# A change to a kernel

A Trainium2 kernel in Tile. Each change is traced through the code before it is run; then its result is given, and at the end why.

## The inputs

From the reference program:

~~~python
D_MODEL = 1024
BATCH = 1
SEQ = 256
DEPTH = 2
GRID_W = 64
CTX_LEN = 256
N_BRANCH = 3
MLA_HEADS = 8
MLA_Q_RANK = 384
MLA_KV_RANK = 256
MLA_NOPE = 64
MLA_ROPE = 32
MLA_V = 64
DIFF_HEADS = 4
DIFF_QK = 64
DIFF_V = 128
RET_HEADS = 4
RET_K = 64
RET_V = 128
RET_CHUNK = 128
BRANCH_W = 512
D_FF = 2816
N_MOD = 9
ROPE_BASE = 10000.0
Q_BLOCK = 128
EPS = 1e-6
PROJ_SIZES = (MLA_Q_RANK, MLA_KV_RANK, MLA_ROPE,
              DIFF_HEADS * 2 * DIFF_QK, DIFF_HEADS * 2 * DIFF_QK, DIFF_HEADS * DIFF_V,
              RET_HEADS * RET_K, RET_HEADS * RET_K, RET_HEADS * RET_V, RET_HEADS * RET_V,
              N_BRANCH * D_MODEL)
PROJ_DIM = sum(PROJ_SIZES)
kernel_name = 'hybrid_mla_diff_retention_trunk'
_drawn_inputs = setup_inputs
def setup_inputs(seed: int = 0) -> dict:
    key = jax.random.key(seed)
    ks = jax.random.split(key, 26)
    f32 = jnp.float32
    d, nl = D_MODEL, DEPTH
    def nrm(i, shape, scale):
        return jax.random.normal(ks[i], shape, f32) * scale
    def gain(i, shape):
        return 1.0 + 0.02 * jax.random.normal(ks[i], shape, f32)
    base_decay = jnp.log(-jnp.log1p(-jnp.exp2(-5.0 - jnp.arange(RET_HEADS, dtype=f32))))
    return {
        'x': nrm(0, (BATCH, SEQ, d), 1.0),
        'c': nrm(1, (BATCH, d), 1.0),
        'ctx': nrm(2, (BATCH, CTX_LEN, d), 1.0),
        'c_ctx': nrm(3, (d,), 1.0),
        'ada_w': nrm(4, (nl, d, N_MOD * d), 0.5 * d ** -0.5),
        'ada_b': nrm(5, (nl, N_MOD * d), 0.02),
        'norm_gain': gain(6, (nl, 3, d)),
        'ffn1_w1': nrm(7, (nl, d, D_FF), d ** -0.5),
        'ffn1_w3': nrm(8, (nl, d, D_FF), d ** -0.5),
        'ffn1_w2': nrm(9, (nl, D_FF, d), D_FF ** -0.5),
        'ffn2_w1': nrm(10, (nl, d, D_FF), d ** -0.5),
        'ffn2_w3': nrm(11, (nl, d, D_FF), d ** -0.5),
        'ffn2_w2': nrm(12, (nl, D_FF, d), D_FF ** -0.5),
        'w_in': nrm(13, (nl, d, PROJ_DIM), d ** -0.5),
        'mla_q_norm': gain(14, (nl, MLA_Q_RANK)),
        'mla_w_qb': nrm(15, (nl, MLA_Q_RANK, MLA_HEADS * (MLA_NOPE + MLA_ROPE)), MLA_Q_RANK ** -0.5),
        'mla_kv_norm': gain(16, (nl, MLA_KV_RANK)),
        'mla_w_kvb': nrm(17, (nl, MLA_KV_RANK, MLA_HEADS * (MLA_NOPE + MLA_V)), MLA_KV_RANK ** -0.5),
        'diff_lambda': nrm(18, (nl, 4, DIFF_QK), 0.1),
        'diff_norm': gain(19, (nl, DIFF_V)),
        'ret_decay': base_decay + 0.05 * jax.random.normal(ks[20], (nl, 2, RET_HEADS), f32),
        'ret_norm': gain(21, (nl, RET_V)),
        'w_branch': nrm(22, (nl, N_BRANCH, BRANCH_W, d), BRANCH_W ** -0.5),
        'w_out': nrm(23, (nl, d, d), d ** -0.5),
        'final_norm': gain(24, (d,)),
    }
def setup_inputs(seed=0):
    import zlib
    import numpy as np
    out = dict(_drawn_inputs(seed))
    spreads = {}
    factors = {'norm_gain': 5.802,
     'mla_q_norm': 8.0,
     'mla_kv_norm': 8.0,
     'diff_norm': 54.358,
     'ret_norm': 8.0,
     'final_norm': 8.084}
    for name, (base, spread) in spreads.items():
        noise = np.random.default_rng([zlib.crc32(name.encode()), seed]).standard_normal(out[name].shape)
        drawn = base * np.exp(spread * noise) if base else spread * noise
        out[name] = jnp.asarray(drawn.astype(out[name].dtype))
    for name, factor in factors.items():
        out[name] = (out[name] * factor).astype(out[name].dtype)
    return out
~~~

## The kernel

This version passes the check below. Parts that the changes do not touch are left out, as marked.

~~~python
import heapq
import math
from collections import deque
from contextlib import ExitStack
import numpy as np
import concourse.bacc as bacc
import concourse.bass as bass
import concourse.tile as tile
from concourse import bass_utils, mybir
F32 = mybir.dt.float32
F32R = mybir.dt.float32r
BF16 = mybir.dt.bfloat16
# ... lines 13 to 17 left out
KD = 8
SEQ = 256
CTX = 256
T = SEQ + CTX
DEPTH = 2
DFF = 2816
NFF = DFF // 128
FF_GROUPS = ((0, 8), (8, 15), (15, 22))
NMOD = 9
EPS = 1e-6
GRID_W = 64
ROPE_BASE = 10000.0
BW = 512
GAP_DIFF = 900
GAP_RET = 4000
GAP_MLA = 700
LAG = (1300, 5500)
HX = slice(0, SEQ)
HC = slice(SEQ, T)
SM_GAIN = 0
SM_ADAB = 24
SM_QN = SM_ADAB + 72
SM_KVN = SM_QN + 3
SM_DN = SM_KVN + 2
SM_RN = SM_DN + 1
SM_DEC = SM_RN + 1
SM_LAM = SM_DEC + 8
SM_FIN = SM_LAM + 256
# ... lines 46 to 54 stand in the diff
            "gg": ("c", 3, T), "PT": ("c", 3, T), "junk": ("c", 3, T), "P": ("p", 4, T), "acc": ("acc", 2, T), "tail": ("b", 2, T),
            "kctx": ("kc", 1, T), "krope": ("kc", 1, T), "diag": ("diag", 2, 128), "zr": ("d", 2, SEQ),
            "kd": ("d", 2, SEQ), "rt": ("e", 2, SEQ), "state": ("e", 2, SEQ),
            "lamj": ("diag", 2, 128)}
    def __init__(self, ctx, tc, a):
        self.tc, self.nc, self.a = tc, tc.nc, a
        mk = lambda name, bufs, **kw: ctx.enter_context(tc.tile_pool(name=name, bufs=bufs, **kw))
        self.cp = mk("cp", 1)
        self.hp = mk("hp", KD)
        self.qkv = mk("qkv", 16)
        self.xp = mk("xp", KD)
        self.rawp = mk("rawp", 4)
        self.wp = mk("wp", 4)
# ... lines 68 to 72 left out
        self.ps_o = mk("ps_o", 1, space=bass.MemoryType.PSUM)
        self.dp = mk("dp", 2, space=bass.MemoryType.DRAM)
        self.clock = {"pe": 0.0, "dve": 0.0, "act": 0.0}
# ... lines 76 to 78 left out
        self.fillq = deque()
        self.adaq = iter(())
        self.owed = 0.0
    def tick(self, ns):
        self.clock["pe"] += ns
        if self.busy:
            return
        while self.events and self.events[0][0] <= self.clock["pe"]:
            self.fire()
    def fire(self):
        t, _, fn = heapq.heappop(self.events)
# ... lines 90 to 93 left out
    def at(self, t, fn):
        heapq.heappush(self.events, (max(t, self.clock["pe"]), self.seq, fn))
        self.seq += 1
    def est(self, eng, ns, after):
        self.clock[eng] = max(self.clock[eng], after) + ns * 1.2 + 60
        return self.clock[eng]
# ... lines 100 to 114 left out
    def until(self, cond):
        while not cond():
            if not self.advance():
                raise RuntimeError("nothing left to do")
    def until_t(self, t):
        while self.clock["pe"] < t:
            if not (self.events and self.events[0][0] <= t) and not self.fillq:
                self.clock["pe"] = t
                return
            self.advance()
# ... lines 125 to 127 left out
    def gap(self, ns):
        t = self.clock["pe"] + ns
        while self.clock["pe"] < t and self.fill_step():
            pass
    def pair(self, name, dt=F32R, pool=None):
        return (pool or self.qkv).tile([128, 2, T], dt, tag="pair", name=name)
    def mm_bank(self):
        return self.ps_mm.tile([128, T], F32, tag="mm", name="mm")
    def s_bank(self):
        return self.ps_s.tile([128, T], F32, tag="s", name="s")
    def t_bank(self):
        return self.ps_t.tile([128, T], F32, tag="t", name="t")
    def o_bank(self):
        return self.ps_o.tile([128, T], F32, tag="o", name="o")
    def tmp(self, name, dt=F32):
        tag, bufs, w = self.TAGS[name]
        return self.tp.tile([128, w * (2 if dt == BF16 else 1)], dt, tag=tag, name=name, bufs=bufs)
    def small(self, w, tag, bufs=3):
        return self.sp.tile([128, w], F32, tag=tag, name=tag, bufs=bufs)
    def unit(self, src, n=1024, big=False):
        nc = self.nc
        raw = self.rawp.tile([128, 1024], F32, tag="raw", name="raw")
        nc.sync.dma_start(raw[:, :n], src)
        if big:
            hi, lo = (self.qkv.tile([128, 1024], F32R, tag="pair", name="wx") for _ in range(2))
        else:
            hi, lo = (self.wp.tile([128, 1024], F32R, tag=g, name=g) for g in ("whi", "wlo"))
        nc.scalar.copy(hi[:, :n], raw[:, :n])
        nc.vector.tensor_tensor(out=lo[:, :n], in0=raw[:, :n], in1=hi[:, :n].bitcast(F32), op=ALU.subtract)
        return hi, lo
    def mm(self, out, lhsT, rhs, start=True, stop=True):
        self.nc.tensor.matmul(out, lhsT=lhsT, rhs=rhs, start=start, stop=stop)
        return max(214.0, out.shape[-1] * 1.67)
# ... lines 161 to 166 left out
    def gemm(self, out, w, acts, cols, m=128, off=0):
        hi, lo = w
        nk = len(acts)
        c = 0.0
        for k, p in enumerate(acts):
            ws = slice(off + k * m, off + (k + 1) * m)
            c += self.mm3(out[:, cols], hi[:, ws], lo[:, ws], p[:, 0, cols], p[:, 1, cols], k == 0, k == nk - 1)
            if k % 2 == 1 or k == nk - 1:
                self.tick(c)
                c = 0.0
                yield
    def run(self, g):
        for _ in g:
            pass
    def consts(self):
        nc, a, cp = self.nc, self.a, self.cp
        cb = cp.tile([128, CB_W], F32, name="cb")
        self.cb = cb
        self.crow = [self.qkv.tile([128, 1024], F32, tag="pair", name="cond") for _ in range(2)]
# ... lines 186 to 197 stand in the diff
        self.gs = [cp.tile([128, 2, 3, KD], F32, name=f"gs{l}") for l in range(DEPTH)]
    def load_x(self):
        self.xT = []
        for k in range(KD):
# ... lines 202 to 207 stand in the diff
        for l in range(1, DEPTH):
            nc.sync.dma_start(self.sm[l], a["smalls"][l])
    def cond(self):
        nc = self.nc
        out = self.crow
        self.crow = None
        if out is None:
            out = []
            for s in range(2):
                t = self.qkv.tile([128, 1024], F32, tag="pair", name="cond")
# ... lines 218 to 227 left out
        self.araw = [self.qkv.tile([128, 1024], F32, tag="pair", name="araw") for _ in range(2)]
# ... lines 229 to 234 left out
    def ada(self, l, mods, cond):
        nc, a = self.nc, self.a
        M, sm = self.mods[l], self.sm[l]
# ... lines 238 to 264 left out
    def sumsq(self, acc, chunk, cols, first, tail=None):
        nc = self.nc
        if tail is not None:
            nc.scalar.activation(tail[:, cols], chunk[:, cols], AF.Square)
        elif first:
            nc.scalar.activation(acc[:, cols], chunk[:, cols], AF.Square)
        else:
            sq = self.tmp("sq")
            nc.scalar.activation(sq[:, cols], chunk[:, cols], AF.Square)
            nc.vector.tensor_tensor(out=acc[:, cols], in0=acc[:, cols], in1=sq[:, cols], op=ALU.add)
# ... lines 275 to 281 left out
    def norm_chain(self, acc, nfeat, cols, apply, lag=1300, tail=None):
        nc = self.nc
        n = (cols.stop - cols.start) // 128
        def sums():
            st = self.t_bank()
# ... lines 287 to 300 left out
        def bcast(dg):
            R = self.t_bank()
# ... lines 303 to 305 left out
            self.tick(c)
            apply(R)
        self.at(self.clock["pe"] + lag, sums)
    def modulate(self, out, chunk, R, gs, sh, cols):
        nc = self.nc
        n = cols.stop - cols.start
        t = self.tmp("mod")
        nc.vector.scalar_tensor_tensor(out=t[:, :n], in0=chunk[:, cols], scalar=gs, in1=R[:, :n],
                                       op0=ALU.mult, op1=ALU.mult)
        hi, lo = out[:, 0, cols], out[:, 1, cols]
        if sh is None:
# ... lines 317 to 323 stand in the diff
        nc = self.nc
        hi, lo = out[:, 0, cols], out[:, 1, cols]
        nc.scalar.copy(hi, src[:, cols])
        nc.vector.tensor_tensor(out=lo, in0=src[:, cols], in1=hi.bitcast(F32), op=ALU.subtract)
    def start_norm(self, l, j, acc, s, cols, tail):
        if s == 0:
            self.hn = [self.pair("h", pool=self.hp) for _ in range(KD)]
            self.hready = set()
        def apply(R):
            for k in range(KD):
# ... lines 334 to 337 left out
    def out_phase(self, getw, acts, l, gm, halves, acc, after, pre):
        nc = self.nc
        cols = slice(halves[0][1].start, halves[-1][1].stop)
        ns = 3 if len(halves) == 2 and after else 0
        tail = self.tmp("tail") if acc is not None else None
# ... lines 343 to 347 left out
        for c in range(KD - ns):
            w = getw(c)
            ps = self.mm_bank()
# ... lines 351 to 357 left out
        if ns:
            last = range(KD - ns, KD)
# ... lines 360 to 390 left out
    def ffn(self, l, i, halves, first, acc, after, pre, begun=None):
        nc, a = self.nc, self.a
        cols = slice(halves[0][1].start, halves[-1][1].stop)
# ... lines 394 to 412 left out
        for gi, (f0, f1) in enumerate(FF_GROUPS):
            gts = start
            start = []
            for f in range(f0 + len(gts), f1):
# ... lines 417 to 419 left out
                self.run(self.gemm(pa, wa, h, cols))
                self.run(self.gemm(pb, wb, h, cols))
                gts.append(self.ff_evac(pa, pb, cols))
                self.hook(2)
            ng = f1 - f0
            w2 = a["w2a"][l, i] if gi == 0 else a["w2b"][l, i, gi - 1]
            end = gi == len(FF_GROUPS) - 1
            self.out_phase(lambda c: self.unit(w2[c], ng * 128), gts, l, gm, halves,
                           acc if end else None, after if end else None, pre if end else None)
    def startup(self):
# ... lines 430 to 451 stand in the diff
        def ada(k):
            raw = self.rawp.tile([128, 1024], F32, tag="raw", name="raw")
            nc.sync.dma_start(raw, a["ada0"][k])
            raw1 = self.qkv.tile([128, 1024], F32, tag="pair", name="raw1")
            nc.sync.dma_start(raw1, a["ada"][0, 1, k])
            w = self.unit(a["wst"][k], 768)
            for j in range(KD):
                self.mm(mp[:, 2 * k:2 * k + 2], raw[:, j * 128:(j + 1) * 128], self.ct[:, j, :], j == 0, j == KD - 1)
            nc.vector.tensor_scalar(out=M[:, :, 0, k], in0=mp[:, 2 * k:2 * k + 2],
                                    scalar1=sm[:, SM_ADAB + k:SM_ADAB + k + 1], scalar2=None, op0=ALU.add)
# ... lines 462 to 466 left out
        for k in range(KD):
            for s, cols in ((0, HX), (1, HC)):
                self.modulate(h[k], self.xT[k], R[:, cols], self.gs[0][:, s, 0, k:k + 1], M[:, s, 0, k:k + 1], cols)
            nxt = ada(k + 1) if k + 1 < KD else None
# ... lines 471 to 476 left out
    def ret_tables(self, l):
        nc = self.nc
        sm = self.sm[l]
# ... lines 480 to 492 left out
    def ret_masks(self):
        nc, a = self.nc, self.a
        M = [self.pair("mask", F32) for _ in range(2)]
        rf, rb = (self.rawp.tile([128, 1024], F32, tag="raw", name="rel") for _ in range(2))
# ... lines 497 to 507 left out
    def lam(self, l, linit):
# ... lines 509 to 518 left out
        n = self.small(1, "neglam", 2)
        nc.vector.tensor_tensor(out=n, in0=e[:, 1:2], in1=e[:, 0:1], op=ALU.subtract)
        nc.vector.tensor_scalar_add(n, n, -linit)
        g = self.small(2, "pgain", 2)
        nc.vector.tensor_scalar_mul(g[:, 0:1], self.sm[l][:, SM_DN:SM_DN + 1], 1.0 - linit)
        nc.vector.tensor_scalar_mul(g[:, 1:2], self.sm[l][:, SM_RN:SM_RN + 1], 0.5)
        self.neglam, self.pgain = n, g
    def rope(self, dst, ps, rows, first, rot, cos, sin, ncols, extra=None):
        nc = self.nc
        r = slice(0, rows)
# ... lines 529 to 536 stand in the diff
            rp = self.t_bank()
            self.tick(self.mm(rp[r, HX], self.cb[r, rot:rot + rows], z[r]))
            t = self.tmp("rt")
            nc.vector.tensor_tensor(out=t[f], in0=rp[f, HX], in1=self.cb[f, sin:sin + SEQ], op=ALU.mult)
            nc.vector.tensor_tensor(out=z[f], in0=z[f], in1=self.cb[f, cos:cos + SEQ], op=ALU.mult)
            nc.vector.tensor_tensor(out=dst[f, HX], in0=z[f], in1=t[f], op=ALU.add)
            if extra is not None:
                extra()
        self.at(self.clock["pe"] + 1200, turn)
    def fm_proj(self, l, u, h, ncols):
        w = self.unit(self.a["win"][l, u])
        ps = self.mm_bank()
        yield from self.gemm(ps, w, h, slice(0, ncols))
        return ps
    def v_proj(self, l, j, h, halves, first=None):
# ... lines 552 to 555 left out
        for s, hc in halves:
# ... lines 557 to 560 left out
            for u in range(4):
                if first is not None:
                    hi, lo = first[u]
                else:
                    hi, lo = self.unit(self.a["wv"][l, j, u])
# ... lines 566 to 579 left out
    def diff_proj(self, l, h, nq):
        self.dqk = []
        for hd in range(4):
            qk = self.pair("dqk", F32)
# ... lines 584 to 587 left out
    def ret_proj(self, l, h, nq):
# ... lines 589 to 607 left out
        for c in range(2):
            g = self.pair("rg", F32)
            for i in range(2):
                ps = yield from self.fm_proj(l, FM_RET_G + 2 * c + i, h, nq)
                th = self.tmp("th")
# ... lines 613 to 616 left out
    def softmax(self, S, nk, scale, P, s):
        nc = self.nc
        w = nk * 128
        m = self.small(1, "m", 4)
        nc.vector.reduce_max(m, S[:, :w], axis=AX.X)
        nm = self.small(1, "nm", 4)
        nc.vector.tensor_scalar_mul(nm, m, -scale)
        nc.scalar.activation(P[:, :w], S[:, :w], AF.Exp, scale=scale, bias=nm, accum_out=s)
        d = self.est("dve", 150 + 1.0 * w, self.clock["pe"])
        return self.est("act", 200 + 0.83 * w, d)
    def transp(self, P, nk, eng):
        nc = self.nc
        pt = self.t_bank()
        w = nk * 128
        for b in range(nk):
            nc.tensor.transpose(pt[:, b * 128:(b + 1) * 128], P[:, b * 128:(b + 1) * 128], self.ident)
        self.tick(nk * 118)
        sb = self.tmp("PT")
        if eng == 0:
            nc.scalar.copy(sb[:, :w], pt[:, :w])
            t = self.est("act", 100 + 0.83 * w, self.clock["pe"])
        else:
            nc.vector.tensor_copy(sb[:, :w], pt[:, :w])
            t = self.est("dve", 100 + 1.0 * w, self.clock["pe"])
        return sb, t
    def back(self, src, nqb):
        nc = self.nc
        yt = self.t_bank()
        for b in range(nqb):
            nc.tensor.transpose(yt[:, b * 128:(b + 1) * 128], src[:, b * 128:(b + 1) * 128], self.ident)
        self.tick(nqb * 118)
        return yt
    def row_norm(self, on, ss, nqb):
        nc = self.nc
        r = self.rstd(ss[:, :nqb], nqb, 1.0 / 128, "rr4")
        o3 = on[:, :nqb * 128].rearrange("p (q f) -> p q f", f=128)
        nc.vector.tensor_tensor(out=o3, in0=o3,
                                in1=r[:, :nqb].rearrange("p (q f) -> p q f", f=1).to_broadcast([128, nqb, 128]),
                                op=ALU.mult)
    def diff_attn(self, l, nqb, gap):
        nc = self.nc
        scale = 64 ** -0.5
# ... lines 659 to 676 stand in the diff
            nc.vector.reciprocal(rc, s)
            c = self.small(1, "c")
            nc.vector.scalar_tensor_tensor(out=c, in0=s[:, 0:1], scalar=rc[:, 1:2], in1=self.neglam,
                                           op0=ALU.mult, op1=ALU.mult)
            nc.vector.scalar_tensor_tensor(out=P[0][:, :w], in0=P[1][:, :w], scalar=c, in1=P[0][:, :w],
                                           op0=ALU.mult, op1=ALU.add)
            ta = self.est("dve", 300 + 1.1 * w, t)
            def tr():
                pt, t = self.transp(P[0], nk, 0)
                left[0] -= 1
                self.at(t, lambda: pv(pt))
            def pv(pt):
                o = self.o_bank()
                c = 0.0
                for b in range(nk):
                    kb = k0 // 128 + b
# ... lines 693 to 695 left out
                qs = slice(qb * 128, (qb + 1) * 128)
# ... lines 697 to 699 left out
                on, ss = st["on"], st["ss"]
# ... lines 701 to 704 left out
                if qb == nqb - 1:
                    self.row_norm(on, ss, nqb)
                    t = self.est("dve", 900, t + 1300)
                    self.at(t, lambda: fin(on))
            def fin(on):
                w = nqb * 128
                yt = self.back(on, nqb)
                yp = self.pair("y")
                hi, lo = yp[:, 0, :w], yp[:, 1, :w]
                nc.scalar.activation(hi, yt[:, :w], AF.Copy, scale=self.pgain[:, 0:1])
                nc.vector.scalar_tensor_tensor(out=lo, in0=yt[:, :w], scalar=self.pgain[:, 0:1], in1=hi.bitcast(F32),
# ... lines 716 to 721 stand in the diff
                self.until(lambda: left[0] < 2)
# ... lines 723 to 728 stand in the diff
        return y
    def ret_attn(self, l, nqb, gap):
        nc = self.nc
        y = [None] * 4
        kcv = self.kctx.rearrange("p (b f) -> p b f", b=2)
        left = [0]
        def unit(hd):
            c, half = hd // 2, 64 * (hd % 2)
            r = slice(half, half + 64)
            qk = self.rqk[c]
# ... lines 739 to 747 left out
            for st in range(nqb // 2):
                t0 = st * SEQ
                S = self.s_bank()
# ... lines 751 to 758 left out
            ta = t
# ... lines 760 to 800 left out
            def fin(on):
                yt = self.back(on, nqb)
                yf = self.tmp("gg")
                nc.vector.scalar_tensor_tensor(out=yf[:, :w], in0=yt[:, :w], scalar=self.pgain[:, 1:2],
                                               in1=self.rg[c][:, hd % 2, :w], op0=ALU.mult, op1=ALU.mult)
                yp = self.pair("y")
                self.split(yp, yf, slice(0, w))
                y[hd] = yp
                left[0] -= 1
            self.at(ta, inner)
        for hd in range(4):
# ... lines 812 to 818 left out
    def mla_proj(self, l, h, nq):
        nc, a = self.nc, self.a
        sm = self.sm[l]
        self.pn = [None, None]
        for j, (base, n, nch, gcol) in enumerate(((FM_P1, T, 2, SM_KVN), (FM_P0, nq, 3, SM_QN))):
            acc = self.tmp("acc")
            raws = []
            for i in range(nch):
                ps = yield from self.fm_proj(l, base + i, h, n)
# ... lines 828 to 833 left out
            def apply(R, j=j, raws=raws, n=n, gcol=gcol):
                pn = [self.pair("pn") for _ in raws]
# ... lines 836 to 840 left out
        ps = self.mm_bank()
        yield from self.gemm(ps[0:96, :], w, h, slice(0, T), m=96)
        self.krope = kr = self.tmp("krope")
        self.rope(kr, ps, 96, 64, CB_RM, CB_MC, CB_MS, T)
    def mla_v(self, l):
        nc = self.nc
        hi, lo = self.unit(self.a["wkvv"][l])
        p1 = self.pn[0]
        self.mv = [self.pair("mv", F32) for _ in range(2)]
        for tb in range(4):
            ps = self.mm_bank()
            t = slice(tb * 128, (tb + 1) * 128)
            c = 0.0
            for k in range(2):
                ws = slice(k * BW, (k + 1) * BW)
                c += self.mm3(ps, p1[k][:, 0, t], p1[k][:, 1, t], hi[:, ws], lo[:, ws], k == 0, k == 1)
            self.tick(c)
            if tb % 2:
# ... lines 859 to 943 stand in the diff
    def merge(self, l, br, y, h, nq, first, last):
        nc, a = self.nc, self.a
        cols = slice(0, nq)
        if first:
            self.acc = [None] * KD
        if last:
            self.hacc = []
        for c in range(KD):
            wg = self.unit(a["win"][l, FM_GATE + br * KD + c])
            if c % 2 == 0:
                wy = self.unit(a["wbr"][l, br, c // 2])
            pg = self.mm_bank()
            yield from self.gemm(pg, wg, h, cols)
            th = self.tmp("th")
            nc.scalar.activation(th[:, cols], pg[:, cols], AF.Tanh, scale=0.5)
            py = self.mm_bank()
            yield from self.gemm(py, wy, y, cols, off=(c % 2) * 512)
            if first:
                self.acc[c] = self.xp.tile([128, T], F32, tag="x", name="acc")
                nc.vector.scalar_tensor_tensor(out=self.acc[c][:, cols], in0=th[:, cols], scalar=1.0, in1=py[:, cols],
                                               op0=ALU.add, op1=ALU.mult)
            else:
                t = self.tmp("gg")
                nc.vector.scalar_tensor_tensor(out=t[:, cols], in0=th[:, cols], scalar=1.0, in1=py[:, cols],
                                               op0=ALU.add, op1=ALU.mult)
                nc.vector.tensor_tensor(out=self.acc[c][:, cols], in0=self.acc[c][:, cols], in1=t[:, cols], op=ALU.add)
            if last:
                hp = self.pair("hacc")
                self.split(hp, self.acc[c], cols)
                self.hacc.append(hp)
    def mixer(self, l, nq, first, spill, acc, after, pre):
        nc, a = self.nc, self.a
        nqb = nq // 128
        halves = ((0, HX), (1, HC))
        self.dv = self.v_proj(l, 0, None, halves, first)
# ... lines 979 to 989 stand in the diff
        self.ret_masks()
        self.fillq.append(self.merge(l, 1, ydiff, h, nq, True, False))
        self.gap(5000)
        yret = self.ret_attn(l, nqb, GAP_RET)
        self.mqk = {}
        self.run(self.mla_proj(l, h, nq))
        self.until(lambda: self.pn[1] is not None)
        self.drain(True)
        self.mla_v(l)
        self.fillq.append(self.merge(l, 2, yret, h, nq, False, False))
        ymla = self.mla_attn(l, nq, nqb, GAP_MLA)
        self.drain(True)
        self.run(self.merge(l, 0, ymla, h, nq, False, True))
        self.xT = []
        for k in range(KD):
            t = self.xp.tile([128, T], F32, tag="x", name="x")
            nc.gpsimd.dma_start(t[:, 0:nq], spill[k][:, 0:nq])
            self.xT.append(t)
        self.out_phase(lambda c: self.unit(a["wout"][l, c]), self.hacc, l, 5, halves if nq == T else halves[:1],
                       acc, after, pre)
    def build(self):
        nc, a = self.nc, self.a
        both = ((0, HX), (1, HC))
        self.consts()
# ... lines 1014 to 1017 left out
        first = None
        for l in range(DEPTH):
            last = l == DEPTH - 1
            halves = both[:1] if last else both
            acc = self.tmp("acc")
            nxt, pre = self.first_units([a["wv"][l, 0, u] for u in range(4)])
# ... lines 1024 to 1027 left out
            first, pre = self.first_units(self.ff_units(l, 1))
# ... lines 1029 to 1032 left out
            acc = self.tmp("acc")
            nxt, pre = (None, None) if last else self.first_units(self.ff_units(l + 1, 0))
            if last:
                done = []
                def fin(R):
                    for k in range(KD):
                        if k % 2 == 0:
                            o2 = self.qkv.tile([128, 2, SEQ], F32, tag="pair", name="fin")
                        o = o2[:, k % 2, :]
                        nc.vector.scalar_tensor_tensor(out=o, in0=self.xT[k][:, HX],
                                                       scalar=self.sm[0][:, SM_FIN + k:SM_FIN + k + 1],
                                                       in1=R[:, HX], op0=ALU.mult, op1=ALU.mult)
                        if k % 2:
                            nc.sync.dma_start(a["out"][:, k - 1:k + 1, :], o2)
                self.ffn(l, 1, halves, first, acc, lambda s, hc, tail: self.norm_chain(acc, D, HX, fin, 1300, tail),
                         lambda i: None)
                self.drain()
            else:
                self.ffn(l, 1, halves, first, acc, lambda *v: self.start_norm(l + 1, 0, acc, *v), pre)
                first = nxt
def _consts():
# ... lines 1054 to 1060 stand in the diff
            for i in range(h):
                cb[s + i + h, base + s + i] = -1.0
# ... lines 1063 to 1069 stand in the diff
        inv = (f(ROPE_BASE) ** (-np.arange(0, d, 2, dtype=f) / f(d))).astype(f)
        ang = (pos.astype(f)[:, None] * inv[None, :]).astype(f)
        c, s = np.cos(ang).T, np.sin(ang).T
        return np.concatenate([c, c]), np.concatenate([s, s])
    for j in range(4):
        c, s = table(32, row if j % 2 == 0 else col)
        cb[32 * j:32 * j + 32, CB_DC:CB_DC + SEQ] = c
        cb[32 * j:32 * j + 32, CB_DS:CB_DS + SEQ] = s
    for j in range(2):
# ... lines 1079 to 1089 stand in the diff
    cb[:, CB_POS + 4:CB_POS + 6] = SEQ - pos
    cb[:, CB_POS + 6:CB_POS + 8] = pos
    j = (np.arange(2)[None, :, None] * 128 + np.arange(128)[:, None, None]).astype(f)
    i = np.arange(SEQ, dtype=f)[None, None, :]
    rel = np.zeros((2, 128, 2, 512), f)
    rel[0, :, 0] = np.maximum(i - j, 0).reshape(128, 512)
    rel[0, :, 1] = (0.125 * (i >= j)).reshape(128, 512)
    rel[1, :, 0] = np.maximum(j - i, 0).reshape(128, 512)
    rel[1, :, 1] = (0.125 * (j >= i)).reshape(128, 512)
    return cb, rel.reshape(2, 128, 1024)
def _cols(w, n):
    k, m = w.shape[-2] // 128, w.shape[-1] // n
    lead = w.shape[:-2]
    w = w.reshape(lead + (k, 128, m, n))
    nl = len(lead)
    return np.ascontiguousarray(w.transpose(tuple(range(nl)) + (nl + 2, nl + 1, nl, nl + 3))).reshape(lead + (m, 128, k * n))
def _fm(v):
    return np.ascontiguousarray(np.swapaxes(v.reshape(v.shape[:-1] + (v.shape[-1] // 128, 128)), -1, -2))
def _layout(i):
    L = DEPTH
# ... lines 1110 to 1122 left out
    g["w2a"] = _cols(w2[:, :, :1024], 128)
    g["w2b"] = np.stack([_cols(w2[:, :, 1024:1920], 128), _cols(w2[:, :, 1920:], 128)], 2)
# ... lines 1125 to 1127 left out
    g["win"] = _cols(np.concatenate([p[3], p[4], p[6], p[7], p[9], p[0], p[1], p[10]], 2), 128)
    z = np.zeros((L, D, 64), w.dtype)
    g["wkr"] = _cols(np.concatenate([z, p[2]], 2), 96)[:, 0]
    v = np.stack([p[5], p[8]], 1)
    g["wv"] = np.ascontiguousarray(v.reshape(L, 2, 4, 2, 128, 512).transpose(0, 1, 2, 4, 3, 5)).reshape(L, 2, 4, 128, 1024)
# ... lines 1133 to 1142 stand in the diff
    g["wout"] = _cols(i["w_out"], 128)
    sm = []
    for l in range(L):
        rep = lambda v: np.repeat(np.asarray(v).reshape(1, -1), 128, 0)
        sm.append(np.concatenate([
# ... lines 1148 to 1151 left out
    g["smalls"] = np.ascontiguousarray(np.stack(sm))
# ... lines 1153 to 1172 left out
~~~

## The check

Each version is built for the chip and then run in the instruction-level simulator with its race detector on. The run must end, and the outputs must be finite and agree with the reference within bounds. A version can fail by a data race, a semaphore race, a deadlock, NaN or inf, wrong values, a read of memory that it has not written, or a refusal by the build. The simulator fills memory that was never written with NaN and refuses most reads of bytes that still belong to an earlier tile. Tile gives a tile its slot at its first write; tiles of one tag take their slots in the order in which the code first writes them, while other ready work may be reordered; a deadlock over slots is found when the kernel is built.

## Change 1, to the kernel above

~~~diff
--- before.py
+++ after.py
@@ -46,9 +46,9 @@
 SM_W = SM_FIN + 8
 FM_DIFF_Q, FM_DIFF_K, FM_RET_Q, FM_RET_K, FM_RET_G, FM_P0, FM_P1, FM_GATE = 0, 4, 8, 10, 12, 16, 19, 21
 N_FM = 45
-CB_ID, CB_ONE, CB_RD, CB_RR, CB_RM = 0, 128, 256, 384, 512
-CB_DC, CB_DS, CB_RC, CB_RS, CB_MC, CB_MS = (640 + 256 * i for i in range(6))
-CB_POS = 640 + 256 * 6
+CB_ID, CB_RD, CB_RR, CB_RM = 0, 128, 256, 384
+CB_DC, CB_DS, CB_RC, CB_RS, CB_MC, CB_MS = (512 + 256 * i for i in range(6))
+CB_POS = 512 + 256 * 6
 CB_W = CB_POS + 8
 class Builder:
     TAGS = {"sq": ("a", 2, T), "mod": ("a", 2, T), "silu": ("b", 2, T), "th": ("b", 2, T), "on": ("b", 2, T),
@@ -186,12 +186,11 @@
         for s in range(2):
             nc.scalar.dma_start(self.crow[s][0:1, :], a["cvec"][s])
         self.ident = cb[:, CB_ID:CB_ID + 128]
-        self.ones = cb[:, CB_ONE:CB_ONE + 128]
+        self.ones = cp.tile([128, 128], F32, name="ones")
+        nc.vector.memset(self.ones, 1.0)
         self.ct = cp.tile([128, KD, 2], F32, name="ct")
         nc.scalar.dma_start(self.ct, a["ct"])
         self.sm = [cp.tile([128, SM_W], F32, name=f"sm{l}") for l in range(DEPTH)]
-        nc.scalar.dma_start(self.sm[0], a["smalls"][0])
-        nc.scalar.dma_start(cb[:, 0:CB_RD], a["consts"][:, 0:CB_RD])
         self.neghalf = cp.tile([128, 4], F32, name="neghalf")
         nc.gpsimd.memset(self.neghalf, -0.5)
         self.mods = [cp.tile([128, 2, NMOD, KD], F32, name=f"mods{l}") for l in range(DEPTH)]
@@ -202,6 +201,8 @@
             t = self.xp.tile([128, T], F32, tag="x", name="x")
             self.nc.sync.dma_start(t, self.a["xc"][k])
             self.xT.append(t)
+        self.nc.sync.dma_start(self.cb[:, 0:CB_RD], self.a["consts"][:, 0:CB_RD])
+        self.nc.sync.dma_start(self.sm[0], self.a["smalls"][0])
     def late_consts(self):
         nc, a = self.nc, self.a
         nc.sync.dma_start(self.cb[:, CB_RD:], a["consts"][:, CB_RD:])
@@ -317,7 +318,7 @@
             nc.scalar.copy(hi, t[:, :n])
             nc.vector.tensor_tensor(out=lo, in0=t[:, :n], in1=hi.bitcast(F32), op=ALU.subtract)
         else:
-            nc.scalar.activation(hi, t[:, :n], AF.Identity, bias=sh)
+            self.last_act = nc.scalar.activation(hi, t[:, :n], AF.Identity, bias=sh).ins
             nc.vector.scalar_tensor_tensor(out=lo, in0=t[:, :n], scalar=sh, in1=hi.bitcast(F32),
                                            op0=ALU.add, op1=ALU.subtract)
     def split(self, out, src, cols):
@@ -430,22 +431,27 @@
         nc, a = self.nc, self.a
         l = 0
         M, sm = self.mods[0], self.sm[0]
+        warm = self.t_bank()
+        for _ in range(12):
+            self.mm(warm[:, 0:128], self.ones, self.ones)
         nc.scalar.activation(self.ct, self.ct, AF.Silu)
-        acc = self.tmp("acc")
+        cond = self.cond()
+        acc, tail = self.tmp("acc"), self.tmp("tail")
         for k in range(KD):
-            self.sumsq(acc, self.xT[k], slice(0, T), k == 0)
+            self.sumsq(acc, self.xT[k], slice(0, T), k == 0, tail if k == KD - 1 else None)
         ab1 = self.small(KD, "ab1", 1)
         nc.vector.tensor_scalar_add(ab1, sm[:, SM_ADAB + KD:SM_ADAB + 2 * KD], 1.0)
         st = self.t_bank()
         for b in range(4):
-            self.mm(st[:, b:b + 1], acc[:, b * 128:(b + 1) * 128], self.ones[:, 0:1])
+            ts = slice(b * 128, (b + 1) * 128)
+            self.mm(st[:, b:b + 1], acc[:, ts], self.ones[:, 0:1], True, False)
+            self.mm(st[:, b:b + 1], tail[:, ts], self.ones[:, 0:1], False, True)
         r = self.rstd(st[:, :4], 4, 1.0 / D, "rstd")
         R = self.t_bank()
         for b in range(4):
             d = self.tmp("diag")
             nc.vector.tensor_scalar_mul(d, self.ident, r[:, b:b + 1])
             self.mm(R[:, b * 128:(b + 1) * 128], self.ones, d)
-        cond = self.cond()
         mp = self.t_bank()
         self.hn = h = [self.pair("h", pool=self.hp) for _ in range(KD)]
         banks = [self.mm_bank(), self.s_bank(), self.mm_bank(), self.s_bank(), self.mm_bank(), self.o_bank()]
@@ -529,8 +535,6 @@
         f = slice(first, rows)
         z = self.tmp("zr")
         nc.scalar.copy(z[r], ps[r, HX])
-        if first:
-            nc.vector.tensor_copy(dst[0:first, HX], ps[0:first, HX])
         if ncols > SEQ:
             nc.scalar.copy(dst[r, HC], ps[r, HC])
         def turn():
@@ -659,18 +663,36 @@
         y = [None] * 4
         left = [0]
         sfree = [0.0]
+        nq = nqb * 128
+        lo, up = slice(0, 64), slice(64, 128)
+        stacks = {}
+        def prep(hd):
+            qk = self.dqk[hd]
+            q, k = qk[:, 0, 0:nq], qk[:, 1, :]
+            qs = self.pair("qs")
+            ks = [self.xp.tile([128, T], F32R, tag="x", name="ks") for _ in range(3)]
+            for i, (a, b) in enumerate(((lo, up), (up, lo))):
+                nc.scalar.copy(qs[a, i, 0:nq], q[a])
+                nc.vector.tensor_tensor(out=qs[b, i, 0:nq], in0=q[a], in1=qs[a, i, 0:nq].bitcast(F32), op=ALU.subtract)
+                nc.scalar.copy(ks[i][a], k[a])
+                nc.gpsimd.tensor_copy(out=ks[i][b], in_=k[a])
+                nc.vector.tensor_tensor(out=ks[2][a], in0=k[a], in1=ks[i][a].bitcast(F32), op=ALU.subtract)
+            self.est("dve", 2400, self.clock["pe"])
+            self.est("act", 2100, self.clock["pe"])
+            stacks[hd] = (qs, ks)
         def unit(hd, qb, st):
             k0 = 0 if qb < 2 else SEQ
             nk = (T - k0) // 128
             w = nk * 128
-            qk = self.dqk[hd]
+            qs, ks = stacks[hd]
             S = [self.s_bank(), self.s_bank()]
             P = [self.tmp("P"), self.tmp("P")]
             s = self.small(2, "ds", 4)
-            for i in range(2):
-                r = slice(64 * i, 64 * i + 64)
-                c = self.mm(S[i][:, :w], qk[r, 0, qb * 128:(qb + 1) * 128], qk[r, 1, k0:T])
-                self.clock["pe"] += c
+            for i, r in enumerate((lo, up)):
+                t = slice(qb * 128, (qb + 1) * 128)
+                nc.tensor.matmul(S[i][:, :w], lhsT=qs[:, i, t], rhs=ks[i][:, k0:T], start=True, stop=False)
+                nc.tensor.matmul(S[i][:, :w], lhsT=qs[r, i, t], rhs=ks[2][r, k0:T], start=False, stop=True)
+                self.clock["pe"] += 2 * w * 0.422
                 t = self.softmax(S[i], nk, scale, P[i], s[:, i:i + 1])
             sfree[0] = t
             rc = self.small(2, "rc")
@@ -716,6 +738,8 @@
                                                op0=ALU.mult, op1=ALU.subtract)
                 y[hd] = yp
             self.at(ta, tr)
+        prep(0)
+        self.gap(3000)
         for hd in range(4):
             st = {}
             for qb in range(nqb):
@@ -723,6 +747,8 @@
                 self.until_t(sfree[0] - 1200)
                 left[0] += 1
                 unit(hd, qb, st)
+                if qb == 0 and hd < 3:
+                    prep(hd + 1)
                 self.tick(0)
                 self.gap(gap)
         self.until(lambda: all(v is not None for v in y))
@@ -859,85 +885,101 @@
                 nc.scalar.copy(self.mv[tb // 2][:, tb % 2, :], ps)
             else:
                 nc.vector.tensor_copy(self.mv[tb // 2][:, tb % 2, :], ps)
+    def mla_rope(self, l, nq):
+        self.qrope = self.pair("qrope", F32)
+        for c in range(2):
+            w = self.unit(self.a["wqr"][l, c], 384)
+            ps = self.mm_bank()
+            yield from self.gemm(ps, w, self.pn[1], slice(0, nq))
+            self.rope(self.qrope[:, c, :], ps, 128, 0, CB_RM, CB_MC, CB_MS, nq)
     def mla_heads(self, l, nq, pr):
         nc, a = self.nc, self.a
-        wq = self.unit(a["wqb"][l, pr], 576)
-        wk = self.unit(a["wkk"][l, pr], 256)
-        kp = self.mm_bank()
-        yield from self.gemm(kp, wk, self.pn[0], slice(0, T))
-        for i in range(2):
-            qk = self.pair("mqk", F32)
-            nc.scalar.copy(qk[0:64, 1, :], kp[64 * i:64 * i + 64, :])
-            nc.gpsimd.tensor_copy(out=qk[64:96, 1, :], in_=self.krope[64:96, :])
+        w = self.unit(a["wqk"][l, pr], 640)
+        qk = [self.pair("mqk", F32) for _ in range(2)]
+        for j, (act, off, n) in enumerate(((self.pn[0], 384, T), (self.pn[1], 0, nq))):
             ps = self.mm_bank()
-            yield from self.gemm(ps[0:96, :], wq, self.pn[1], slice(0, nq), m=96, off=288 * i)
-            def done(hd=2 * pr + i, qk=qk):
-                self.mqk[hd] = qk
-            self.rope(qk[:, 0, :], ps, 96, 64, CB_RM, CB_MC, CB_MS, nq, done)
+            yield from self.gemm(ps, w, act, slice(0, n), off=off)
+            for i in range(2):
+                t = qk[i][:, 1 - j, 0:n]
+                hd = 2 * pr + i
+                if (i + j) % 2:
+                    nc.vector.tensor_copy(t[0:64], ps[64 * i:64 * i + 64, 0:n])
+                else:
+                    nc.scalar.copy(t[0:64], ps[64 * i:64 * i + 64, 0:n])
+                r = (hd % 4) * 32
+                src = self.qrope[r:r + 32, hd // 4, 0:n] if j else self.krope[64:96, 0:n]
+                nc.gpsimd.tensor_copy(out=t[64:96], in_=src)
+        def done():
+            self.mqk[pr] = qk
+        self.at(self.clock["pe"] + 2500, done)
     def mla_attn(self, l, nq, nqb, gap):
         nc = self.nc
         scale = 96 ** -0.5
         y = [None] * 4
         left = [0]
-        sfree = deque([0.0, 0.0])
-        def unit(hd, qb, st):
+        sfree = [0.0]
+        def unit(pr, qb, st):
             k0 = 0 if qb < 2 else SEQ
             nk = (T - k0) // 128
             w = nk * 128
-            qk = self.mqk[hd]
-            S = self.s_bank()
-            self.clock["pe"] += self.mm(S[:, :w], qk[0:96, 0, qb * 128:(qb + 1) * 128], qk[0:96, 1, k0:T])
-            P = self.tmp("P")
-            s = self.small(1, "msum", 6)
-            t = self.softmax(S, nk, scale, P, s)
-            sfree.append(t)
-            rc = self.small(1, "mrc", 6)
-            nc.vector.reciprocal(rc, s)
-            ta = t
+            qk = self.mqk[pr]
+            S = [self.s_bank(), self.s_bank()]
+            P = [self.tmp("P"), self.tmp("P")]
+            s = self.small(2, "ms2", 4)
+            rc = self.small(2, "mrc", 4)
+            ta = [0.0, 0.0]
+            for i in range(2):
+                self.clock["pe"] += self.mm(S[i][:, :w], qk[i][0:96, 0, qb * 128:(qb + 1) * 128], qk[i][0:96, 1, k0:T])
+                t = self.softmax(S[i], nk, scale, P[i], s[:, i:i + 1])
+                nc.vector.reciprocal(rc[:, i:i + 1], s[:, i:i + 1])
+                if i:
+                    nc.scalar.activation(P[i][:, :w], P[i][:, :w], AF.Copy, scale=rc[:, i:i + 1])
+                    ta[i] = self.est("act", 120 + 0.83 * w, t + 150)
+                else:
+                    nc.vector.tensor_scalar_mul(P[i][:, :w], P[i][:, :w], rc[:, i:i + 1])
+                    ta[i] = self.est("dve", 200 + 0.6 * w, t)
+            sfree[0] = t
             def tr():
-                pt, t = self.transp(P, nk, qb % 2)
+                pts = []
+                for i in range(2):
+                    pt, t = self.transp(P[i], nk, 1 - i)
+                    pts.append(pt)
                 left[0] -= 1
-                self.at(t, lambda: pv(pt))
-            def pv(pt):
-                o = self.o_bank()
+                self.at(t, lambda: pv(pts))
+            def pv(pts):
+                if not st:
+                    st["o"] = self.o_bank()
+                o = st["o"]
                 c = 0.0
                 for b in range(nk):
                     kb = k0 // 128 + b
-                    c += self.mm(o[:, 0:64], pt[:, b * 128:(b + 1) * 128],
-                                 self.mv[kb // 2][:, kb % 2, hd * 64:(hd + 1) * 64], b == 0, b == nk - 1)
+                    for i in range(2):
+                        hd = 2 * pr + i
+                        self.mm(o[64 * i:64 * i + 64, qb * 128:(qb + 1) * 128],
+                                self.mv[kb // 2][:, kb % 2, hd * 64:(hd + 1) * 64],
+                                pts[i][:, b * 128:(b + 1) * 128], b == 0, b == nk - 1)
+                    c += 270
                 self.tick(c)
-                if not st:
-                    st["on"] = self.tmp("on")
-                on = st["on"]
-                f0 = qb * 128 + 64 * (hd % 2)
-                nc.scalar.activation(on[:, f0:f0 + 64], o[:, 0:64], AF.Copy, scale=rc)
-                if qb == nqb - 1 and hd % 2 == 1:
-                    self.at(self.est("act", 150, self.clock["pe"]) + 300, lambda: fin(on))
-            def fin(on):
-                yt = self.back(on, nqb)
-                yp = self.pair("y")
-                self.split(yp, yt, slice(0, nqb * 128))
-                y[hd // 2] = yp
-            self.at(ta, tr)
-        nxt = self.mla_heads(l, nq, 0)
-        self.run(nxt)
+                if qb == nqb - 1:
+                    yp = self.pair("y")
+                    self.split(yp, o, slice(0, nqb * 128))
+                    y[pr] = yp
+            self.at(max(ta), tr)
+        self.run(self.mla_rope(l, nq))
+        self.run(self.mla_heads(l, nq, 0))
         for pr in range(4):
             nxt = self.mla_heads(l, nq, pr + 1) if pr < 3 else iter(())
             st = {}
-            n = 0
-            for i in range(2):
-                hd = 2 * pr + i
-                self.until(lambda: self.mqk.get(hd) is not None)
-                for qb in range(nqb):
-                    self.until(lambda: left[0] < 3)
-                    self.until_t(sfree.popleft() - 600)
-                    left[0] += 1
-                    unit(hd, qb, st)
-                    self.tick(0)
-                    n += 1
-                    if n > 1:
-                        next(nxt, None)
-                    self.gap(gap)
+            self.until(lambda: self.mqk.get(pr) is not None)
+            for qb in range(nqb):
+                self.until(lambda: left[0] < 2)
+                self.until_t(sfree[0] - 1500)
+                left[0] += 1
+                unit(pr, qb, st)
+                self.tick(0)
+                for _ in range(4 // nqb):
+                    next(nxt, None)
+                self.gap(gap)
             self.run(nxt)
         self.until(lambda: all(v is not None for v in y))
         return y
@@ -979,11 +1021,13 @@
         h = self.hn
         for k in range(KD):
             nc.gpsimd.dma_start(spill[k][:, 0:nq], self.xT[k][:, 0:nq])
-        self.lam(l, 0.8 - 0.6 * math.exp(-0.3 * l))
+        with self.tc.issue_after(self.last_act):
+            self.lam(l, 0.8 - 0.6 * math.exp(-0.3 * l))
         self.run(self.diff_proj(l, h, nq))
         self.rv = self.v_proj(l, 1, h, ((None, slice(0, T)),))
         self.drain()
-        self.ret_tables(l)
+        with self.tc.issue_after(self.last_act):
+            self.ret_tables(l)
         self.fillq.append(self.ret_proj(l, h, nq))
         ydiff = self.diff_attn(l, nqb, GAP_DIFF)
         self.drain(True)
@@ -1054,7 +1098,6 @@
     f = np.float32
     cb = np.zeros((128, CB_W), f)
     cb[:, CB_ID:CB_ID + 128] = np.eye(128, dtype=f)
-    cb[:, CB_ONE:CB_ONE + 128] = 1.0
     def rot(base, rows, dim, first=0):
         h = dim // 2
         for s in range(first, rows, dim):
@@ -1063,7 +1106,7 @@
                 cb[s + i, base + s + i + h] = 1.0
     rot(CB_RD, 128, 32)
     rot(CB_RR, 128, 64)
-    rot(CB_RM, 96, 16, 64)
+    rot(CB_RM, 128, 16)
     t = np.arange(SEQ)
     row, col = (t // GRID_W).astype(f), (t % GRID_W).astype(f)
     def table(d, pos):
@@ -1079,11 +1122,10 @@
         c, s = table(64, t)
         cb[64 * j:64 * j + 64, CB_RC:CB_RC + SEQ] = c
         cb[64 * j:64 * j + 64, CB_RS:CB_RS + SEQ] = s
-    for j in range(2):
-        c, s = table(16, row if j == 0 else col)
-        cb[64 + 16 * j:80 + 16 * j, CB_MC:CB_MC + SEQ] = c
-        cb[64 + 16 * j:80 + 16 * j, CB_MS:CB_MS + SEQ] = s
-    cb[:64, CB_MC:CB_MC + SEQ] = 1.0
+    for j in range(8):
+        c, s = table(16, row if j % 2 == 0 else col)
+        cb[16 * j:16 * j + 16, CB_MC:CB_MC + SEQ] = c
+        cb[16 * j:16 * j + 16, CB_MS:CB_MS + SEQ] = s
     pos = np.arange(SEQ, dtype=f).reshape(2, 128).T
     cb[:, CB_POS:CB_POS + 2] = pos + 1
     cb[:, CB_POS + 2:CB_POS + 4] = SEQ - 1 - pos
@@ -1133,10 +1175,12 @@
     kvb = i["mla_w_kvb"].reshape(L, 256, 8, 128)
     kn = np.ascontiguousarray(kvb[..., :64]).reshape(L, 256, 512)
     kv = np.ascontiguousarray(kvb[..., 64:]).reshape(L, 2, 128, 512)
-    g["wkk"] = _cols(kn, 128)
+    kn = _cols(kn, 128)
     g["wkvv"] = np.ascontiguousarray(kv.transpose(0, 2, 1, 3)).reshape(L, 128, 1024)
-    qb = i["mla_w_qb"].reshape(L, 3, 128, 4, 2, 96)
-    g["wqb"] = np.ascontiguousarray(qb.transpose(0, 3, 2, 4, 1, 5)).reshape(L, 4, 128, 576)
+    qb = i["mla_w_qb"].reshape(L, 384, 8, 96)
+    qn = _cols(np.ascontiguousarray(qb[..., :64]).reshape(L, 384, 512), 128)
+    g["wqr"] = _cols(np.ascontiguousarray(qb[..., 64:]).reshape(L, 384, 256), 128)
+    g["wqk"] = np.concatenate([qn, kn], 3)
     wb = _cols(i["w_branch"], 128)
     wb = wb[:, [0, 1, 2]].reshape(L, 3, 4, 2, 128, 512).transpose(0, 1, 2, 4, 3, 5)
     g["wbr"] = np.ascontiguousarray(wb).reshape(L, 3, 4, 128, 1024)
~~~

### Trace

1. Hunks in order.
- `CB_ONE` goes, later columns move down 128, and `CB_W` shrinks.
- `ones` becomes its own tile, filled by a VectorE memset.
- The identity and `sm[0]` DMAs move from `consts` to `load_x`.
- `modulate` stores `last_act`.
- `startup` gets 12 warm-up matmuls, an earlier `cond()` and a `tail` sum.
- `rope` loses the copy of rows 0:first.
- `diff_attn` gets `prep`, with `qs` (tag pair) and three `ks` (tag x), and split F32R score matmuls.
- MLA gets `mla_rope`, pairwise heads, normalised P, and PV into one shared `o` bank.
- `lam` and `ret_tables` sit inside `issue_after`.
- Host tables and the weights `wqr` and `wqk` change.

2. Constants. `ones` costs 512 bytes and `cb` loses 512, so space is even. Does anything read `ident` or `sm[0]` before `load_x`? The printed part of `consts` only takes views. `startup` reads `sm` in `ab1` and `ident` in the `diag` loop. Lines 1014 to 1017 are left out, but `startup` already reads `self.xT`, which `load_x` makes. `late_consts` loads `CB_RD:`, which still meets `0:CB_RD` exactly.

3. Startup PSUM. `warm` is written and never read, so it frees after its twelfth matmul. Then come `st`, `R` and `mp`; `R` and `mp` overlap, as before. `cond()` no longer runs while `R` is held. Its body is left out.

4. Startup sums. k=0 writes `acc`, k=1..6 add to it, k=7 writes `tail[:, 0:512]`. Each column b gets start with `acc`, then stop with `tail`. The start of b+1 clears written bits over the bank, but column b is already complete, and the Trainium skill's PSUM page says only bits are cleared, not data.

5. `rope` without the low copy. The `krope` call has first=64, so rows 0:64 of HX are now unwritten. The readers use `self.krope[64:96, 0:n]`, all written: HX by `turn`, HC by `nc.scalar.copy(dst[r, HC], ps[r, HC])`. The matmul reads `z[0:96]`, fully written. `rot(CB_RM, 128, 16)` is block diagonal in 16s, so its 96×96 corner is closed. Rows 64:80 have j=4 (row) and 80:96 j=5 (col), the old tables.

6. `prep` algebra. For i=0, a=lo: `qs[lo,0]` is q high, `qs[up,0]` is q residual, and `ks[0]` holds k high in both halves. The 128-row matmul gives qh·kh + ql·kh. The second uses `qs[r,0]` and `ks[2][r]`, giving qh·kl. For i=1, a=up and r=up, so `qs[up,1]` is high and `ks[2][up]` was written with i=1. All 512 key columns and nq query columns are written before use. Both SBUF inputs of each subtract start at a, in the same quadrant. GpSimd touches SBUF only. Names: `pv` assigns its own `qs`, and `fin` its own `lo`; neither disturbs `unit`.

7. Are the `dqk` values complete at `prep(0)`? `rope` defers them through an event, and `self.drain()` stands between `diff_proj` and `diff_attn`. Tile orders the accesses that are emitted afterwards.

8. Tag x, 8 slots. xT's last reads are the modulates and spill DMAs, both earlier. `prep(0)` and `prep(1)` hold 6. `prep(2)` comes after `unit(1,0)`, so every unit of head 0 precedes it and its three slots come back. `merge` takes its eight `acc` tiles after `diff_attn`.

9. Tag pair in `diff_attn`, 16 slots. At `prep(1)`: dqk 3, qs 2, dv and rv about 4, ret up to about 4, so 13. Later heads swap dqk for y. It fits.

10. Host weights. `wqr` is [L,2,128,384]; row (hd%4)*32 in chunk hd//4 matches 32 columns per head. `wqk` is 384+256=640 wide; q reads off=0 over three chunks, k off=384 over two, ending at 640. The slice `[:, :640]` fits the raw tile.

11. Is `qrope` written, in program order, before the GpSimd copy reads it? The turn event for c=0 fires while c=1's gemm ticks, or soon after. Pair 0 needs only `hd // 4 == 0`. The c=1 turn is due 1200 ns on; pairs 2 and 3, its readers, come many microseconds later. For pair 0, c=0's turn has the whole c=1 gemm plus both gemms of `mla_heads` behind it, well over 1200 even at nq=256. `run` is called at top level, where `tick` fires events.

12. MLA PV. `o[64*i:64*i+64, qb*128:...]` with i=0 is quadrants 0-1, i=1 is 2-3. The interleaved groups are open in one bank, but the PSUM page makes groups in different quadrants independent, and different column tiles may share a bank. A start for qb=1 clears bits only; qb=0 is finished. The result is V^T P^T, features on partitions, the layout the old back-transpose gave. P was scaled per query row before the transpose.

13. Event order for the one `o` bank. `tr` fires at `max(ta)` and `pv` at the ACT time; both clocks only grow, so pv runs qb 0..3 in order and `split` precedes the next pair's `o_bank()`. Nothing else in this phase takes `o`.

14. PT tag, 3 slots: if `tr(qb+1)` comes before `pv(qb)`, four tiles are wanted. The fourth is written by a copy waiting on `pv(qb)`, which needs only the first two, already copied, so this resolves.

15. Tag pair in MLA, the tightest spot: pn 5, mv 2, yret up to 4 until merge ends, qrope 1, mqk 2+2 makes 16. y0 takes a slot of mqk0, freed by S matmuls. In pair 1 the second mqk2 tile is the 17th. It waits for the S matmuls of `unit(1,3)`, which need only mqk1 and the two s banks. Suppose y0 falls behind it in order: `split` stalls, pv(1,0) stalls, PT fills. The S banks of unit(1,2) still drain into P tiles freed by tr(1,0), so unit(1,3)'s S matmuls run and free mqk1. For mqk3, the last gemm on `pn[0]` frees two. Any ada tiles live here sit in left-out lines.

16. `issue_after(self.last_act)`: that activation is traced earlier and does not depend on `lam` or `ret_tables`, so the edges point backwards only. Mixer norms pass a shift, judging by the modulation layout; `startup` certainly sets the attribute.

17. P tag: two units outstanding by `left[0] < 2`, four tiles, four slots. `ms2` and `mrc` have four each.

18. Nothing printed fails. The riskiest new use is the extra pair slot for `qrope` beside pairwise `mqk`; it is closed by `self.mm(S[i][:, :w], qk[i][0:96, ...])`, which frees mqk without needing a later pair tile. The shared `o` bank is closed by separate quadrants. The forecast is a pass, with some doubt left for unseen slot users.

Verdict before the run: it passes the check (chance of passing: 80 in 100).

### Result

The version deadlocked.

~~~text
DeadlockException: Deadlock detected!
Tile x_17122 (needed by I-17123, InstDMACopy from kernel.py::1050) is waiting for a slot of tag 'x' (without tag= or offset=, a tile's tag is its name) of pool 'xp' (bufs=8); all of that tag's slots are held by acc_14851, acc_14950, acc_15081, acc_15148, acc_15223, acc_15287, acc_15627, acc_15675.
Tile whi_16197 (needed by I-16199, InstTensorCopy from kernel.py::155) is waiting for a slot of tag 'whi' (without tag= or offset=, a tile's tag is its name) of pool 'wp' (bufs=4); all of that tag's slots are held by whi_15807, whi_16023, whi_16130, whi_16136.
Tile raw_16529 (needed by I-16530, InstDMACopy from kernel.py::150) is waiting for a slot of tag 'raw' (without tag= or offset=, a tile's tag is its name) of pool 'rawp' (bufs=4); all of that tag's slots are held by raw_16195, raw_16308, raw_16440, raw_16446.
Tile o_16081 (needed by I-16082, InstMatmult from kernel.py::159) is waiting for a slot of tag 'o' (without tag= or offset=, a tile's tag is its name) of pool 'ps_o' (bufs=1); all of that tag's slots are held by o_16012.
Tile y_16078 (needed by I-16079, InstTensorCopy from kernel.py::327) is waiting for a slot of tag 'pair' of pool 'qkv' (bufs=16); all of that tag's slots are held by mqk_15864, mqk_15865, mqk_16027, mqk_16028, mv_15683, mv_15684, pn_15486, pn_15487, pn_15581, pn_15582, pn_15583, qrope_15717, y_15009, y_15134, y_15201, y_15325.
If the tiles on a line above must be live at the same time, raise bufs= for their tag or give some of them another tag.
  line 1209, in kernel: with tile.TileContext(nc) as tc:
~~~

## Trying a fix

Step 15 names this fault and wrongly closes it. `y_16078`, which the numbering marks as likely the first MLA y, wants a 17th slot of tag `pair`. All 16 are held: pn 5, mv 2, `qrope_15717`, yret 4, and the mqk of pairs 1 and 2, 4. Its `split` must empty `o_16012`; the next `o_16081` waits, and likely every later matmul behind I-16082, the S matmuls that would free mqk1 among them. The set-off line is `self.qrope = self.pair("qrope", F32)`. A repair can take one long-lived tile out of the tag.

~~~diff
--- before.py
+++ after.py
@@ -887,5 +887,5 @@
                 nc.vector.tensor_copy(self.mv[tb // 2][:, tb % 2, :], ps)
     def mla_rope(self, l, nq):
-        self.qrope = self.pair("qrope", F32)
+        self.qrope = self.rawp.tile([128, 2, T], F32, tag="raw", name="qrope")
         for c in range(2):
             w = self.unit(self.a["wqr"][l, c], 384)
~~~

Without qrope the first y makes 16 of 16; later, mqk3 is first written after the gemm that ends both tiles of `pn[0]`, so the count falls to 15. A raw slot has the same 4096 bytes. qrope leaves three raw slots, and each `unit` needs one only until its two copies. Risks are raw users in left-out lines, the three PT slots shared with merge's `gg`, and faults hidden so far. A pass is more likely than not. Chance of passing: 76 in 100.

The patched version passed the check.

The pass bears out the cause and that three `raw` slots are enough; the patched version was not run on a chip. The patch cures the fault. `qrope` and the pairwise heads stay. It gives up one of four `raw` slots while `qrope` lives, so fewer weight loads can run ahead. "Its two copies" is wrong: `unit` reads `raw` in one `nc.scalar.copy` and one subtract. That PV blocks later matmuls stays likely.

## Why change 1 failed

The rule is the stated slot rule: a first write waits for a free slot of its tag, and a slot comes back only after the old tile's last use. Before the change the same peak had no `qrope`, which left the sixteenth slot for y. The `o` bank was also emptied by an activation into `on`, so the release of `o` did not hang on a `pair` slot.

On a chip. The build stops while the instructions are being ordered, so no program exists and nothing reaches a chip.

The trace in hindsight. Step 15 closed the right shortage wrongly. "y0 takes a slot of mqk0" assumed that y0 is written before pair 2's tiles. But `left[0] -= 1` stands in `tr`, so `unit(1,0)` and the calls of `next(nxt, None)` that create and first write pair 2's tiles can precede pair 0's last `pv`, and pair 2 then takes those two slots.

The step did ask about y0 falling behind. It took the score matmuls of `unit(1,3)` as free to overtake a PV that waits for the only `o` slot, and no such release came.

The step also never asked what finishes `merge(l, 2, ...)` and releases `yret`: that work stands behind the same stall. Step 13 checked the order of `o_bank()` but not that its release needs a `pair` slot. Step 14 said that `pv(qb)` needs only its first two PT tiles, but the first `pv` of a pair also needs the `o` slot. Step 18 repeats step 15's closure. The patched version passed with the `pair` tag relieved, so no second fault lay behind this one for the check.

To carry over. When a change adds a long-lived tile to a shared tag, count the tag at its peak with event-delayed outputs written last. Accept a release only if the work that gives it does not stand behind the stalled write, here through the single `o` bank and the queued merge.
